# A change to a kernel

A Trainium2 kernel in raw Bass. Each change is traced through the code before it is run; then its result is given, and at the end why.

## The inputs

From the reference program:

~~~python
D_MODEL = 1024
BATCH = 1
SEQ = 512
DEPTH = 1
HEAD_DIM = 128
HEADS_PER_GROUP = 4
DILATION_GROUPS = ((128, 1), (512, 4), (2048, 16))
N_GROUPS = 3
ATT_WIDTH = HEADS_PER_GROUP * HEAD_DIM
QKV_WIDTH = N_GROUPS * ATT_WIDTH
BAND_BLOCK = 128
LRU_WIDTH = D_MODEL
LRU_BLOCKS = 16
LRU_BLOCK_DIM = LRU_WIDTH // LRU_BLOCKS
CONV_WIDTH = 4
LRU_C = 8.0
N_BRANCHES = 2
NORM_EPS = 1e-6
NEG_INF = -1e30
SPLIT_SIZES = (QKV_WIDTH, QKV_WIDTH, QKV_WIDTH, ATT_WIDTH, LRU_WIDTH, LRU_WIDTH, N_BRANCHES * D_MODEL)
IN_WIDTH = 3 * QKV_WIDTH + ATT_WIDTH + 2 * LRU_WIDTH + N_BRANCHES * D_MODEL
DEPTH_2 = 2
GRID_W = 64
CTX_LEN = 256
D_MIX = D_MODEL
N_MIXERS = 4
GROUP_W = D_MIX // N_MIXERS
N_PARTS = 10
D_IN = N_PARTS * GROUP_W
CONV_A_K = 31
DIFF_HEADS = 4
DIFF_DQK = GROUP_W // (2 * DIFF_HEADS)
DIFF_DV = 2 * DIFF_DQK
ROPE_HALF = DIFF_DQK // 2
ROPE_BASE = 10000.0
Q_BLOCK = 128
CHUNK = 128
SG_GROUPS = 4
SG_DIM = GROUP_W // SG_GROUPS
CONV_D_K = 3
D_FF = 4 * D_MODEL
def setup_inputs(seed=0):
    out = dict(first_inputs(seed))
    for name, value in second_inputs(seed + 1).items():
        if name != "x":
            out[name + "_2"] = value
    return out
def setup_inputs(seed=0):
    import zlib
    import numpy as np
    out = dict(_drawn_inputs(seed))
    spreads = {}
    factors = {'b_mod': 3.873,
     'g_pre': 3.011,
     'conv_b': 6.335,
     'b_rg': 60.387,
     'b_ig': 48.782,
     'g_post': 3.747,
     'conv_a_b_2': 8.0,
     'ln_a_g_2': 7.551,
     'ln_a_b_2': 64.0,
     'lam_q1_2': 4.619,
     'lam_k1_2': 6.512,
     'lam_q2_2': 8.0,
     'lam_k2_2': 8.0,
     'subln_g_2': 7.421,
     'sg_ln_g_2': 8.0,
     'sg_ln_b_2': 64.0,
     'sg_b_2': 7.877,
     'norm2_g_2': 4.059}
    for name, (base, spread) in spreads.items():
        noise = np.random.default_rng([zlib.crc32(name.encode()), seed]).standard_normal(out[name].shape)
        drawn = base * np.exp(spread * noise) if base else spread * noise
        out[name] = __import__('jax').numpy.asarray(drawn.astype(out[name].dtype))
    for name, factor in factors.items():
        out[name] = (out[name] * factor).astype(out[name].dtype)
    return out
~~~

## The kernel

This version passes the check below. Parts that the changes do not touch are left out, as marked.

~~~python
import math
from contextlib import ExitStack
import numpy as np
import concourse.bass as bass
from concourse import mybir
F32 = mybir.dt.float32
F32R = mybir.dt.float32r
ACT = mybir.ActivationFunctionType
ALU = mybir.AluOpType
AX_X = mybir.AxisListType.X
P = 128
D = 1024
KT = D // P
T = 512
# ... lines 15 to 19 left out
CW = 256
WF = KT * CW
L2 = 2
GW = 256
TAPS_A = 31
FF = 4096
NFB = FF // D
XPA = TX + 60
XPD = TX + 4
CONV_STEPS = 2 * TAPS_A
# ... lines 30 to 36 stand in the diff
C_MRG = C_GL + N_GL
C_PB = C_MRG + N_MRG
C_ATT = C_PB + N_PB
C_PA = C_ATT + 2 * N_ATT
C_WO = C_PA + N_PA
C_L = C_WO + N_WO
N_WIN, N_WOUT, N_FF = 10, 4, 8 * NFB
HANDED = (C_GL + 1, C_MRG + N_MRG + 1, C_ATT + 1)
N_L = N_WIN + N_WOUT + N_FF
N_CHUNKS = C_L + L2 * N_L
M1, M2 = 3 * KT, 6 * KT
# ... lines 48 to 67 stand in the diff
            take(C_L + N_WIN + N_WOUT + 8 * b + m_, 2 if m_ < 4 else 1)
    assert t == N_MV
    return slots
MV_SLOTS = mv_slots()
# ... lines 72 to 77 left out
VOFF, NV = {}, 0
for _n, _k in VECS:
    VOFF[_n] = (NV, _k)
    NV += _k
class Plan:
    def __init__(self, l):
        self.per = 5 if l == 0 else 4
        self.units = 4 * self.per
        self.cut = 3 * self.per
        self.u0 = 20 * l
        self.a, self.b = (6, 68) if l == 0 else (6, 65)
        self.v_t = 1
        self.mean, self.sums, self.spread, self.turn, self.mix = (53, 56, 57, 60, 62) if l == 0 else (44, 49, 52, 56, 59)
# ... lines 91 to 101 left out
class Map:
    def __init__(self, nc, base):
        self.nc, self.base = nc, ceil32(base)
    def at(self, name, shape, kb, dt=F32):
        n = 4
        for s in shape[1:]:
            n *= s
        assert self.base + int(kb * 1024) + n <= self.nc.sbuf_usable_end, name
        return self.nc.alloc_sbuf_tensor_at(name, list(shape), dt, offset=self.base + int(kb * 1024))
class Chain:
    def __init__(self, eng, sem):
        self.eng, self.sem, self.n = eng, sem, 0
    def link(self, ins):
        ins.then_inc(self.sem, 1)
# ... lines 116 to 130 stand in the diff
            sem(f"{name}_{x}") for x in ("scaled", "high", "shifted", "low"))
def tile(ap, i):
    return ap[:, bass.ds(i, 1), :].rearrange("p o t -> p (o t)")
def build(nc, wst, mst, cbt, vec, xin, cin, gst, cst, msk, rop, row, sgw, sgb, out):
    with ExitStack() as ctx:
# ... lines 136 to 147 stand in the diff
        mvc = m.at("mvc", [P, 2 * M2], 86.0625)
        consts = m.at("consts", [P, 4 * P], 86.5)
        ident, ones, perm = consts[:, 0:P], consts[:, P:2 * P], consts[:, 2 * P:3 * P]
        avg = consts[:, 3 * P:4 * P]
        small = m.at("small", [P, 512], 88.5)
        mask = m.at("mask", [P, 772], 90.5)
        hxh = m.at("hxh", [P, KT, T], 96, F32R)
        hxl = m.at("hxl", [P, KT, T], 112, F32R)
        def vcol(name, j=0, n=None):
            o, k = VOFF[name]
            return vecs[:, o + j:o + (k if n is None else j + n)]
        cols = [0]
        def scol(n):
# ... lines 161 to 168 stand in the diff
        sdx, rsx, sdq, rsq, epsc = scol(4), scol(4), scol(2), scol(2), scol(1)
        nmx, lsum, rsum = scol(2), scol(2), scol(2)
        mod2_0 = cols[0]
# ... lines 172 to 178 left out
        banks = ctx.enter_context(nc.psum_tensor("banks", [P, 8, 512], F32))
        acc = banks[:, 0:4, :].rearrange("p (c b) t -> p c (b t)", c=2)
        aux = banks[:, 4:8, :]
# ... lines 182 to 185 left out
        score = flat[:, 2560:4096]
        y_att = [flat[:, 2048 + 1024 * c:2048 + 1024 * c + TX] for c in range(2)]
# ... lines 188 to 193 stand in the diff
        gates = m.at("gates", [P, 2 * KT, T], 128)
        gate_a = gates[:, 0:KT, :]
        mv_sb = m.at("mv_sb", [P, D], 156)
        mix = gates[:, KT:2 * KT, :]
        uc = m.at("uc", [P, KT, T], 160)
# ... lines 199 to 202 left out
        r_, i_, tau, a_, z_, x_ = (lr[:, k, :] for k in range(6))
        wgate = m.at("wgate", [P, 2, 2 * P], 76)
        qkvg = m.at("qkvg", [P, 2 * N_ATT, T], 160)
        att = m.at("att", [P, 4, T], 76)
        vn = m.at("vn", [P, 12, P], 200)
        s_sb = m.at("s_sb", [P, 2, 768], 48)
        pt = m.at("pt", [P, 2, 768], 54)
        ath = m.at("ath", [P, 4, T], 160, F32R)
        atl = m.at("atl", [P, 4, T], 168, F32R)
        o32 = m.at("o32", [P, KT, T], 176)
        nsq = m.at("nsq", [P, KT, T], 160)
        nt_ = m.at("nt_", [P, 2, T], 192)
# ... lines 215 to 250 left out
        fxl = m.at("fxl", [P, KT, T], 160, F32R)
        fch = m.at("fch", [P, KT, TC], 176, F32R)
# ... lines 253 to 259 stand in the diff
        mv_loaded = [sem(f"mv_loaded{s}") for s in range(MV_RING)]
        mv_used, mv_half = sem("mv_used"), sem("mv_half")
        ld_c1, ld_c2 = sem("ld_c1"), sem("ld_c2")
        acc_ready = [sem(f"acc_ready{c}") for c in range(2)]
        acc_free = [sem(f"acc_free{c}") for c in range(2)]
        silu_c = sem("silu_c")
        mod_cols = sem("mod_cols")
        dve_step = sem("dve_step")
        qk_dram = [nc.dram_tensor(f"qk_parts{l}", (4, 2, P, TX), F32, kind="Internal").ap() for l in range(L2)]
        x_dram = [nc.dram_tensor(f"x_kept{l}", (P, KT, T), F32, kind="Internal").ap() for l in range(L2)]
        qk_kept = [sem(f"qk_kept{b}") for b in range(2)]
        x_kept = sem("x_kept")
        stacked = [sem(f"stacked{b}") for b in range(2)]
        x_back = [sem(f"x_back{b}") for b in range(2)]
        SX = Side(sem, "x_norm", T, aux[:, 3, 0:4], aux[:, 1, 0:T], sdx, rsx, ntx)
        SC = Side(sem, "c_norm", TC, aux[:, 0, 0:2], aux[:, 2, 0:TC], sdq, rsq, ntc)
        eps_set, coefs = sem("eps_set"), sem("coefs")
        ctx_part, x_part, ctx_free, x_free = (sem(x) for x in ("ctx_part", "x_part", "ctx_free", "x_free"))
        u_tap0 = sem("u_tap0")
        g_loaded = [sem(f"g_loaded{s}") for s in range(2)]
# ... lines 280 to 282 left out
        at_vt, at_vn, at_s, at_m, at_nm, at_e, at_p, at_t, at_pt, at_o, at_out = (
            sem(f"at_{x}") for x in ("vt", "vn", "s", "m", "nm", "e", "p", "t", "pt", "o", "out"))
# ... lines 285 to 288 left out
        ld_ctx, ld_vec = sem("ld_ctx"), sem("ld_vec")
# ... lines 290 to 295 left out
        m_mean, m_cen, m_sq, m_st, m_sd, m_rs, m_bc, m_t, m_fin, gelus = (
            sem(f"ln_{x}") for x in ("mean", "cen", "sq", "st", "sd", "rs", "bc", "t", "fin", "gelu"))
# ... lines 298 to 300 left out
        q_s, q_m, q_e, q_w, q_t, q_pt, q_o, q_on = (
            sem(f"diff_{x}") for x in ("s", "m", "e", "w", "t", "pt", "o", "on"))
        o_sq, o_var, o_sd, o_n, o_t = (sem(f"sub_{x}") for x in ("sq", "var", "sd", "n", "t"))
        sg_added = sem("sg_added")
# ... lines 305 to 311 stand in the diff
            n_ff.append(Norm(SX, True))
            c_mix.append(Norm(SC, True))
# ... lines 314 to 317 left out
        def attend(pe, hp):
            base = 8 * hp
            for c in range(2):
                pe.wait_ge(acc_free[c], C_ATT + (hp + 1) * N_ATT)
# ... lines 322 to 369 left out
        def attend_act(act, hp):
            base = 8 * hp
            def exps(u):
                act.wait_ge(at_nm, u + 1)
                act.activation(s_sb[:, u % 2, :], s_sb[:, u % 2, :], ACT.Exp, bias=nmx[:, u % 2:u % 2 + 1],
                               accum_out=lsum[:, u % 2:u % 2 + 1]).then_inc(at_e, 1)
# ... lines 376 to 422 left out
        def layer(pe, l, gemm, norm_sums, norm_spread, wait_low, weights, step):
# ... lines 424 to 426 left out
            nj = 6 if l == 0 else 4
# ... lines 428 to 444 left out
            def scores(v):
                h, j = v // p.per, v % p.per
                st = stack[h % 2]
# ... lines 448 to 671 left out
        def layer_act(act, l, split, norm_square, norm_root, norm_high, mod_shift):
# ... lines 673 to 760 left out
            def scaled(v):
# ... lines 762 to 764 left out
                for e in range(1 if j < 4 else 2):
                    ins = act.activation(onat[:, j + e, 64 * h:64 * h + 64], vals[:, 64 * e:64 * e + 64], ACT.Identity,
                                         scale=drs[:, z + 2 * e:z + 2 * e + 1])
# ... lines 768 to 923 left out
            if l == 0:
# ... lines 925 to 931 stand in the diff
                for k in range(KT):
                    norm_high(SX, n_mix[1], hxh, k, mod_shift(0, k, 0))
# ... lines 934 to 939 left out
        def layer_dve(dve, link, l, split, norm_inverse, norm_scale, modulate, modulation, coefficients):
# ... lines 941 to 943 left out
            nj = wx // P
# ... lines 945 to 958 left out
            def rotate(b):
                src, scale = qk[b], (QSCALE, 1.0)[b]
# ... lines 961 to 975 left out
            def conv(count):
                for _ in range(min(count, CONV_STEPS - taps[0])):
                    tap, c = taps[0] // 2, taps[0] % 2
# ... lines 979 to 982 left out
                    else:
                        dve.wait_ge(conv_step, CONV_STEPS * l + taps[0] - 1)
                        ins = dve.scalar_tensor_tensor(aconv[:, c, 0:wc], gpad[:, c, tap:tap + wc], w,
# ... lines 986 to 988 left out
            for j in range(5):
                n = base + j
                if j == 1:
                    dve.wait_ge(pads, l + 1)
                    for c in range(2):
                        dve.wait_ge(acc_free[c], n + 1)
                        for o, d, w in ((0, 15, T), (T, T + 45, TC))[:2 if two else 1]:
                            ins = dve.tensor_tensor(gpad[:, c, d:d + w], av[:, c, o:o + w], sigt[:, c, o:o + w], ALU.mult)
# ... lines 997 to 1160 left out
            def residual(t, c, part, segs, done):
                for z in segs:
# ... lines 1163 to 1165 left out
                    ins = dve.scalar_tensor_tensor(x_, acc[:, c, o:o + w], small[:, bass.ds(2 * t + g0, 1)], x_,
# ... lines 1167 to 1199 left out
            def ff(b, end=False):
                for i in range(2):
                    for s in range(2):
                        n = 8 * b + (base + 2 * i + s)
                        for c in range(2):
# ... lines 1205 to 1211 left out
                            ins = dve.tensor_tensor(fxl[:, t, :], fsq[:, c, 0:T], fxh[:, t, :].bitcast(F32), ALU.subtract)
                            if two:
                                ins = dve.tensor_tensor(fcl[:, t, :], fsq[:, c, T:TX], fch[:, t, :].bitcast(F32),
# ... lines 1215 to 1218 left out
                for i in range(4):
# ... lines 1220 to 1240 left out
                    if end and two and i == 2:
                        ff_modulation(b, 7)
                        dve.wait_ge(mv_used, N_MV)
            for b in range(NFB):
                ff(b, end=(b == NFB - 1))
        @block.sync
        def _(sync):
# ... lines 1248 to 1263 stand in the diff
                else:
                    sync.wait_ge(x_done, KT)
                sync.dma_start(x_dram[l], xT[:]).then_inc(x_kept, 16)
# ... lines 1267 to 1289 left out
            def bring_back(l, part):
# ... lines 1291 to 1293 left out
                sync.dma_start(xT[:, k, :], x_dram[l][:, k, :]).then_inc(x_back[part], 16)
                if part and l == 0:
                    sync.dma_start(cT[:], cin).then_inc(x_back[1], 16)
            for n in range(N_CHUNKS):
                if n == C_L + N_WIN + N_WOUT:
                    sync.wait_ge(y_lo, KT)
                    sync.dma_start(rows[:], row[1]).then_inc(ld_rows[1], 16)
                    sync.dma_start(rope[:], rop).then_inc(ld_rope[1], 16)
                l, j = divmod(n - C_L, N_L)
                if l >= 0 and j == 0:
# ... lines 1304 to 1310 stand in the diff
                if l >= 0 and j == 3:
                    keep_qk(l, 1)
# ... lines 1313 to 1317 left out
            for k in range(KT):
                sync.wait_ge(x_done, KT + k + 1)
                sync.dma_start(out[:, k, :], xT[:, k, :]).then_inc(stored, 16)
            sync.wait_ge(stored, 16 * KT)
        @block.gpsimd
        def _(pool):
# ... lines 1324 to 1330 stand in the diff
                    pool.wait_ge(SC.shifted, KT * q.m + k + 1)
                    pool.tensor_tensor(hcl[:, k, :], ntc[:, k % 3, :], hch[:, k, :].bitcast(F32), ALU.subtract
                                       ).then_inc(SC.low, 1)
# ... lines 1334 to 1340 stand in the diff
            pool.wait_ge(atl_done, 4)
            pool.dma_start(cT[:], cin).then_inc(ld_ctx, 16)
            add_square(SX, n_post, nsq, 1)
# ... lines 1344 to 1367 left out
        def _(pe):
            def gemm(n, s, rhs, first=False, ready=None, between={}, order=tuple(range(KT)), at=None):
                weights(n)
                steps = [(k, c) for k in order for c in range(2)] if ready else \
                    [(k, c) for c in range(2) for k in order]
                for k, c in steps:
# ... lines 1374 to 1387 stand in the diff
                pe.wait_ge(d.squared, KT * (q.i + 1))
                for j in range(d.nj):
                    last = pe.matmul(d.st[:, j:j + 1], sq[:, slot, j * P:(j + 1) * P], ones[:, 0:1], start=False,
                                     stop=True, skip_group_check=True)
                last.then_inc(d.summed, 1)
# ... lines 1393 to 1396 left out
                                     start=True, stop=True)
                last.then_inc(d.spread, 1)
# ... lines 1399 to 1409 stand in the diff
                        last = pe.matmul(o, w[:, k, c, :], r[part][:, k, :],
                                         start=(k == order[0] and w is wh and part == 0),
# ... lines 1412 to 1422 stand in the diff
                    pe.wait_ge(lru_ri, 2 * j)
                for g in range(2):
                    last = pe.matmul(aux[:, 1 + g, :], wgate[:, j % 2, g * P:(g + 1) * P], tile(uc, j),
# ... lines 1426 to 1428 left out
            for j in range(N_PB):
                gemm(C_PB + j, j % 2, [(bh, bl, 0, T)], at=own_bank,
                     ready=None if j else lambda k: pe.wait_ge(lru_lo, k + 1))
            for hp in range(2):
# ... lines 1433 to 1445 stand in the diff
                    if c < 2:
                        pe.wait_ge(acc_free[c], n)
# ... lines 1448 to 1454 left out
                    last.then_inc(pa_ready if c < 2 else acc_ready[c % 2], 1)
# ... lines 1456 to 1477 left out
            for l in range(L2):
                layer(pe, l, gemm, norm_sums, norm_spread, wait_low, weights, step)
            norm_sums(SX, n_fin, nsqf)
            norm_spread(SX, n_fin)
# ... lines 1482 to 1500 stand in the diff
                act.wait_ge(d.summed, q.i + 1)
                act.activation(d.sd, d.st, ACT.Sqrt, bias=epsc, scale=1.0 / D).then_inc(d.rooted, 1)
            def norm_high(d, q, hi, k, shift):
                act.wait_ge(d.scaled, KT * q.m + k + 1)
                act.activation(hi[:, k, :], d.nt[:, k % 3, :], ACT.Identity, bias=shift).then_inc(d.high, 1)
                if d is SC:
                    act.wait_ge(d.high, KT * q.m + k + 1)
                    act.activation(d.nt[:, k % 3, :], d.nt[:, k % 3, :], ACT.Identity, bias=shift).then_inc(d.shifted, 1)
# ... lines 1509 to 1542 stand in the diff
                    for c in range(2):
                        act.wait_ge(acc_ready[c], 2 * i + s + C_GL + 1)
                        act.activation(tile(sg, 4 * i + 2 * s + c), own_bank(s, c), ACT.Silu
# ... lines 1546 to 1548 left out
            def merged(j):
                for c in range(2):
                    act.wait_ge(acc_ready[c], C_MRG + j + 1)
                    if j == N_MRG - 1:
                        act.wait_ge(mv_used, MV_SLOTS[C_MRG - 1][-1] + 1)
# ... lines 1554 to 1628 left out
            for l in range(L2):
                layer_act(act, l, split, norm_square, norm_root, norm_high, mod_shift)
        @block.vector
        def _(dve):
# ... lines 1633 to 1648 stand in the diff
                        if t > M1:
                            dve.wait_ge(mv_half, t - M1)
                        dve.scalar_tensor_tensor(out, w, 1.0, c2[:, 0], ALU.mult, ALU.mult,
                                                 accum_out=mvc[:, col:col + 1]).then_inc(mv_half, 1)
                        dve.scalar_tensor_tensor(w, w, 1.0, c2[:, 1], ALU.mult, ALU.mult,
                                                 accum_out=mvc[:, col + 1:col + 2]).then_inc(mv_used, 1)
            def norm_inverse(d, q):
                dve.wait_ge(d.rooted, q.i + 1)
                dve.reciprocal(d.rs, d.sd).then_inc(d.inverted, 1)
            def norm_scale(d, q, src, k, scale):
                if k == 0:
                    dve.wait_ge(d.spread, q.i + 1)
                if k >= 3:
                    dve.wait_ge(d.low, KT * q.m + k - 2)
                dve.scalar_tensor_tensor(d.nt[:, k % 3, :], src[:, k, :], scale, d.bc, ALU.mult, ALU.mult
                                         ).then_inc(d.scaled, 1)
            def norm_low(d, q, hi, lo, k, shift):
                dve.wait_ge(d.high, KT * q.m + k + 1)
                dve.scalar_tensor_tensor(lo[:, k, :], d.nt[:, k % 3, :], shift, hi[:, k, :].bitcast(F32),
                                         ALU.add, ALU.subtract).then_inc(d.low, 1)
# ... lines 1669 to 1679 left out
            def coefficients(l):
                link(dve.tensor_tensor(mod2, mvc[:], vcol(f"ada_b{l}"), ALU.add))
                for i, g in enumerate(("n1g", "n2g")):
                    o = 2 * KT * (3 * i + 1)
# ... lines 1684 to 1696 stand in the diff
            link(dve.tensor_tensor(l_z, l_z, l_e, ALU.mult))
            link(dve.tensor_tensor(l_z2, l_z, l_z, ALU.mult))
            link(dve.tensor_scalar(l_q, l_z2, 1.0 / 19, None, ALU.mult))
            for d in range(17, 1, -2):
                link(dve.scalar_tensor_tensor(l_q, l_q, 1.0 / d, l_z2, ALU.add, ALU.mult))
            link(dve.scalar_tensor_tensor(l_q, l_q, 1.0, l_z, ALU.add, ALU.mult))
# ... lines 1703 to 1744 stand in the diff
                dve.wait_ge(lru_ta, 2 * j + 2)
                link(dve.tensor_tensor(z_, a_, a_, ALU.mult))
                dve.scalar_tensor_tensor(z_, z_, 1.0, tau, ALU.add, ALU.mult).then_inc(lru_z, 1)
# ... lines 1748 to 1753 left out
                dve.tensor_tensor(tile(bl, j), x_, tile(bh, j).bitcast(F32), ALU.subtract).then_inc(lru_lo, 1)
            split(C_MRG + N_MRG + 1)
            for i in range(0, N_PB // 2):
                for s in range(2):
                    for c in range(2):
                        dve.wait_ge(acc_ready[c], 2 * i + s + C_PB + 1)
                        g = tile(gates, 4 * i + (KT + 2 * s + c))
                        dve.tensor_tensor(g, own_bank(s, c), g, ALU.mult).then_inc(acc_free[c], 1)
                    split(2 * i + s + C_PB + 2)
                    modulation(MV_SLOTS[2 * i + s + C_PB])
            for hp in range(2):
                n0 = C_ATT + hp * N_ATT
                for i in range(0, N_ATT // 2 - 1):
                    for s in range(2):
                        n = 2 * i + s + n0
# ... lines 1769 to 1784 stand in the diff
                dve.tensor_tensor(atl[:, k, :], att[:, k, :], ath[:, k, :].bitcast(F32), ALU.subtract
                                  ).then_inc(atl_done, 1)
            for j in range(N_PA):
                for c in range(4):
                    t = 4 * j + c
                    dve.wait_ge(pa_ready if c < 2 else acc_ready[c % 2], 2 * j + c + 1 if c < 2 else C_PA + j + 1)
                    ins = dve.tensor_tensor(nt_[:, t % 2, :], acc[:, c % 2, 0:T], gate_a[:, t, :], ALU.mult)
                    ins.then_inc(pa_free if c < 2 else acc_free[c % 2], 1)
                    dve.wait_ge(pa_free if c < 2 else acc_free[c % 2], 2 * j + c + 1 if c < 2 else C_PA + j + 1)
                    dve.tensor_tensor(mix[:, t, :], mix[:, t, :], nt_[:, t % 2, :], ALU.add).then_inc(mix_done, 1)
# ... lines 1795 to 1798 left out
            for j in range(N_WO):
                n = C_WO + j
                for c in range(2):
                    dve.wait_ge(SX.squared, KT * n_post.i + 2 * j + c + 1)
# ... lines 1803 to 1806 left out
                if j == 1:
                    norm_inverse(SC, c_mix[0])
                if j == 2:
                    modulate(SC, c_mix[0], cT, hch, hcl, 0, 1, turns=range(4, KT + 1))
            norm_inverse(SX, n_post)
            dve.wait_ge(SX.spread, n_post.i + 1)
            for k in range(KT + 1):
                if k < KT:
                    if k > 1:
                        dve.wait_ge(x_done, k - 1)
                    dve.scalar_tensor_tensor(nt_[:, k % 2, :], o32[:, k, :], r1[:, k:k + 1], SX.bc, ALU.mult, ALU.mult
# ... lines 1818 to 1839 left out
def layout(inp):
# ... lines 1841 to 1844 left out
    for hp in range(2):
# ... lines 1846 to 1862 left out
    cbt = [np.broadcast_to(r, (P, D)) for r in (inp["c"][0], inp["c_2"][0], inp["c_ctx_2"])]
# ... lines 1864 to 1879 left out
    gst = np.zeros((KT, P, 2, P), np.float32)
# ... lines 1881 to 1897 left out
def tables():
    ident = np.eye(P, dtype=np.float32)
    ones = np.ones((P, P), np.float32)
# ... lines 1901 to 1904 left out
    cst = np.concatenate([ident, ones, perm, np.full((P, P), 1.0 / GW, np.float32)], 1)
# ... lines 1906 to 1911 left out
    msk = np.concatenate([band, np.zeros((P, 1)), g1, g2], 1).astype(np.float32)
# ... lines 1913 to 1922 left out
    data = layout(inputs)
# ... lines 1924 to 1933 left out
~~~

## The check

Each version is built for the chip and then run in the instruction-level simulator with its race detector on. The run must end, and the outputs must be finite and agree with the reference within bounds. A version can fail by a data race, a semaphore race, a deadlock, NaN or inf, wrong values, a read of memory that it has not written, or a refusal by the build. The simulator fills memory that was never written with NaN and refuses most reads of bytes that still belong to an earlier tile.

## Change 1, to the kernel above

~~~diff
--- before.py
+++ after.py
@@ -30,7 +30,6 @@
 QSCALE = 32 ** -0.5
 W_IN_ORDER = (0, 1, 2, 3, 4, 6, 5, 8, 9, 7)
 Y_ORDER = (4, 5, 6, 7, 0, 1, 2, 3)
-N_SMALL = 3 * 16
 N_U, N_GL, N_MRG, N_PB, N_ATT, N_PA, N_WO = 4, 4, 8, 4, 10, 2, 4
 C_U = 0
 C_GL = C_U + N_U
@@ -48,20 +47,25 @@
 N_MV = M1 + L2 * M2
 MV_RING = 3
 W_RING = 3
+N_FIRST = 3
+def w_place(n):
+    return n if n < 5 else n % W_RING
+def mv_tile(t):
+    return t // 2 + (0 if t % 2 else KT) if t < 2 * KT else t
 def mv_slots():
     slots, t = {}, 2 * KT
     def take(n, count):
         nonlocal t
         slots[n] = range(t, t + count)
         t += count
-    for n in range(C_U, C_U + N_U):
-        take(n, 2)
     for n in range(C_GL, C_GL + N_GL):
         take(n, 3)
     for n in range(C_PB, C_PB + N_PB):
         take(n, 3)
     for n in range(C_ATT, C_ATT + N_ATT - 2):
         take(n, 3)
+    for n in range(C_ATT + N_ATT, C_ATT + 2 * N_ATT - 2):
+        take(n, 1)
     assert t == M1 + M2
     for b in range(NFB):
         for m_ in range(8):
@@ -116,15 +120,16 @@
         self.n += 1
         self.eng.wait_ge(self.sem, self.n)
 class Norm:
-    def __init__(self, side, modulates):
-        self.i, self.m = side.norms, side.modulating
+    def __init__(self, side, modulates, added=True):
+        self.i, self.m, self.a = side.norms, side.modulating, (KT - 2) * side.adding
         side.norms += 1
         side.modulating += modulates
+        side.adding += added
 class Side:
     def __init__(self, sem, name, w, st, bc, sd, rs, nt):
         self.w, self.nj = w, w // P
         self.st, self.bc, self.sd, self.rs, self.nt = st, bc, sd, rs, nt
-        self.norms = self.modulating = 0
+        self.norms = self.modulating = self.adding = 0
         self.squared, self.added, self.summed, self.rooted, self.inverted, self.spread = (
             sem(f"{name}_{x}") for x in ("squared", "added", "summed", "rooted", "inverted", "spread"))
         self.scaled, self.high, self.shifted, self.low = (
@@ -136,12 +141,16 @@
         m = Map(nc, nc.sbuf_base)
         def sem(name):
             return ctx.enter_context(nc.semaphore(name))
-        raw = [m.at(f"raw{s}", [P, WF], 8 * s) for s in range(W_RING)]
-        wlo = [m.at(f"wlo{s}", [P, WF], 8 * s, F32R) for s in range(W_RING)]
-        whi = [m.at(f"whi{s}", [P, WF], 24 + 8 * s, F32R) for s in range(2)]
+        places = (0, 8, 16, 136, 192)
+        raw = [m.at(f"raw{s}", [P, WF], kb) for s, kb in enumerate(places)]
+        wlo = [m.at(f"wlo{s}", [P, WF], kb, F32R) for s, kb in enumerate(places)]
+        whi = [m.at(f"whi{s}", [P, WF], kb, F32R) for s, kb in enumerate((24, 32, 40, 144))]
+        raw_f = m.at("raw_f", [P, N_FIRST, WF], 0)
+        wlo_f = m.at("wlo_f", [P, N_FIRST, WF], 0, F32R)
+        whi_f = m.at("whi_f", [P, N_FIRST, WF], 24, F32R)
         c2b = m.at("c2b", [P, 2, D], 40)
         mvr = m.at("mvr", [P, MV_RING, D], 48)
-        c1b = m.at("c1b", [P, D], 176)
+        c1b = m.at("c1b", [P, D], 200)
         xT = m.at("xT", [P, KT, T], 60)
         cT = m.at("cT", [P, KT, TC], 76)
         vecs = m.at("vecs", [P, NV], 84)
@@ -161,8 +170,7 @@
             cols[0] += n
             return small[:, cols[0] - n:cols[0]]
         mod1 = scol(24)
-        a1, r1 = scol(8), scol(8)
-        sp0 = cols[0]
+        a1, a1_0, r1 = scol(8), scol(8), scol(8)
         sp, nsp = scol(8), scol(8)
         l_abs, l_e, l_z, l_z2, l_q, l_m = (scol(8) for _ in range(6))
         varc, sdc, rsc = scol(8), scol(8), scol(8)
@@ -188,6 +196,8 @@
         mv_ps = aux[:, 1:3, :].rearrange("p a b -> p (a b)")
         ps_st = aux[:, 3, 0:16]
         def own_bank(n, c):
+            if n in (2, 3):
+                return aux[:, 2 * c + n - 2, :]
             return acc[:, c, T * (n % 2):T * (n % 2) + T]
         auxf = aux.rearrange("p a b -> p (a b)")
         bcast = aux[:, 1:3, :].rearrange("p a b -> p (a b)")
@@ -253,7 +263,11 @@
         fcl = m.at("fcl", [P, KT, TC], 184, F32R)
         relu = m.at("relu", [P, 2, TX], 192)
         fsq = m.at("fsq", [P, 2, TX], 198)
-        ld_small = sem("ld_small")
+        ld_const, ld_mask = sem("ld_const"), sem("ld_mask")
+        ld_x = [sem(f"ld_x{i}") for i in range(2)]
+        w_first = [sem(f"w_first{k}") for k in range(4)]
+        first_hi, first_lo = sem("first_hi"), sem("first_lo")
+        w_next = [sem(f"w_next{s}") for s in range(2)]
         w_loaded = [sem(f"w_loaded{s}") for s in range(W_RING)]
         w_hi = sem("w_hi")
         w_lo = sem("w_lo")
@@ -305,7 +319,7 @@
         f_relu, f_hi, f_sq, f_lo = (sem(f"ff_{x}") for x in ("relu", "hi", "sq", "lo"))
         qk_hi, qk_lo = sem("qk_hi"), sem("qk_lo")
         stored = sem("stored")
-        n_pre, n_post = Norm(SX, True), Norm(SX, False)
+        n_pre, n_post = Norm(SX, True, added=False), Norm(SX, False)
         n_mix, n_ff, c_mix, c_ff = [], [], [], []
         for l in range(L2):
             n_mix.append(Norm(SX, True))
@@ -925,7 +939,7 @@
                 for c in range(2):
                     act.wait_ge(x_free, c + 1)
                     if c:
-                        act.wait_ge(SX.added, (KT - 2) * n_mix[1].i + 1)
+                        act.wait_ge(SX.added, n_mix[1].a + 1)
                     act.activation(nsq3[:, 1 if c else KT - 2, :], xT[:, KT - 2 + c, :], ACT.Square).then_inc(SX.squared, 1)
                 norm_root(SX, n_mix[1])
                 act.wait_ge(coefs, 3)
@@ -1248,16 +1262,26 @@
             def load_mv(t):
                 if t >= MV_RING:
                     sync.wait_ge(mv_used, t - MV_RING + 1)
-                sync.dma_start(mvr[:, t % MV_RING, :], mst[t]).then_inc(mv_loaded[t % MV_RING], 16)
+                sync.dma_start(mvr[:, t % MV_RING, :], mst[mv_tile(t)]).then_inc(mv_loaded[t % MV_RING], 16)
             def load_w(n):
-                if n >= W_RING:
-                    sync.wait_ge(acc_ready[1], n - W_RING + 1)
+                sync.wait_ge(acc_ready[1], n - W_RING + 1)
                 sync.dma_start(raw[n % W_RING][:], wst[n]).then_inc(w_loaded[n % W_RING], 16)
             for t in range(2 * KT):
                 load_mv(t)
-                if t in (7, 11):
-                    load_w(t // 4 - 1)
-            load_w(2)
+                if t % 2:
+                    if t > 8:
+                        sync.wait_ge(first_hi, t // 2 - 3)
+                    f = slice(CW * (t // 2), CW * (t // 2) + CW)
+                    sync.dma_start(raw_f[:, :, f], wst[0:N_FIRST, :, f].rearrange("n p f -> p n f")).then_inc(w_first[t // 2 % 4], 16)
+            for n in (N_FIRST, N_FIRST + 1):
+                sync.dma_start(raw[n][:], wst[n]).then_inc(w_next[n - N_FIRST], 16)
+            sync.wait_ge(acc_ready[1], N_FIRST)
+            sync.dma_start(raw[5 % W_RING][:], wst[5]).then_inc(w_loaded[5 % W_RING], 16)
+            for v in range(2):
+                sync.dma_start(c2b[:, v, :], cbt[1 + v]).then_inc(ld_c2, 16)
+            for j in range(2):
+                sync.dma_start(wgate[:, j, :], gst[j]).then_inc(g_loaded[j], 16)
+            sync.dma_start(mask[:], msk).then_inc(ld_mask, 16)
             def keep_x(l):
                 if l:
                     sync.wait_ge(x_free, 2)
@@ -1304,7 +1328,7 @@
                     keep_x(l)
                 for t in MV_SLOTS.get(n, ()):
                     load_mv(t)
-                if n + W_RING < N_CHUNKS:
+                if 5 < n + W_RING < N_CHUNKS:
                     load_w(n + W_RING)
                 if l >= 0 and j == 2:
                     keep_qk(l, 0)
@@ -1324,7 +1348,7 @@
             def add_square(d, q, sq, k):
                 pool.wait_ge(d.squared, KT * q.i + k + 1)
                 if k > 1:
-                    pool.wait_ge(d.added, (KT - 2) * q.i + k - 1)
+                    pool.wait_ge(d.added, q.a + k - 1)
                 pool.tensor_tensor(sq[:, 0, :], sq[:, 0, :], sq[:, k, :], ALU.add).then_inc(d.added, 1)
             def context_low(q, turns=range(KT)):
                 for k in turns:
@@ -1334,7 +1358,6 @@
             def add_squares(d, q, sq):
                 for k in range(1, KT - 1):
                     add_square(d, q, sq, k)
-            add_squares(SX, n_pre, nsq)
             pool.wait_ge(at_out, 16)
             pool.dma_start(rope[:], rop).then_inc(ld_rope[0], 16)
             pool.dma_start(rows[:], row[0]).then_inc(ld_rows[0], 16)
@@ -1374,14 +1397,14 @@
                     if (c, k) in between:
                         between[c, k]()
                     if k == order[0] and not first:
-                        pe.wait_ge(acc_free[c], n if at is None or n in HANDED else n - 1)
+                        pe.wait_ge(acc_free[c], n if at is None or n in HANDED else n - 3 if n < 6 else n - 1)
                     if ready and c == 0:
                         ready(k)
                     last = step(n, s, k, c, rhs, order, at and (lambda r: at(n, c)))
                     if k == order[-1]:
                         last.then_inc(acc_ready[c], 1)
             def norm_sums(d, q, sq, slot=KT - 1):
-                pe.wait_ge(d.added, (KT - 2) * (q.i + 1))
+                pe.wait_ge(d.added, q.a + KT - 2)
                 for j in range(d.nj):
                     pe.matmul(d.st[:, j:j + 1], sq[:, 0, j * P:(j + 1) * P], ones[:, 0:1], start=(j == 0), stop=False,
                               skip_group_check=True)
@@ -1399,11 +1422,11 @@
             def wait_low(d, q, k):
                 pe.wait_ge(d.low, KT * q.m + k + 1)
             def weights(n):
-                pe.wait_ge(w_hi, n + 1)
-                pe.wait_ge(w_lo, n + 1)
+                pe.wait_ge(w_hi, n + 1 - N_FIRST)
+                pe.wait_ge(w_lo, n + 1 - N_FIRST)
             def step(n, s, k, c, rhs, order=(0, KT - 1), at=None):
                 wh = whi[s][:].rearrange("p (k c f) -> p k c f", k=KT, f=P)
-                wl = wlo[n % W_RING][:].rearrange("p (k c f) -> p k c f", k=KT, f=P)
+                wl = wlo[w_place(n)][:].rearrange("p (k c f) -> p k c f", k=KT, f=P)
                 for w, part in ((wh, 0), (wh, 1), (wl, 0)):
                     for r in rhs:
                         o = at(r) if at else acc[:, c, r[2]:r[2] + r[3]]
@@ -1412,11 +1435,25 @@
                                          stop=(k == order[-1] and w is wl))
                 return last
             HX = [(hxh, hxl, 0, T)]
-            pe.wait_ge(ld_small, N_SMALL)
-            norm_sums(SX, n_pre, nsq)
+            pe.wait_ge(ld_const, 16)
+            for k in range(KT):
+                pe.wait_ge(SX.squared, k + 1)
+                for j in range(SX.nj):
+                    last = pe.matmul(SX.st[:, j:j + 1], nsq[:, k, j * P:(j + 1) * P], ones[:, 0:1],
+                                     start=(k == 0 and j == 0), stop=(k == KT - 1), skip_group_check=True)
+            last.then_inc(SX.summed, 1)
             norm_spread(SX, n_pre)
-            for n in range(C_MRG):
-                gemm(n, n % 2, HX, first=(n < 2), ready=None if n else lambda k: wait_low(SX, n_pre, k), at=own_bank)
+            for k in range(KT):
+                pe.wait_ge(first_lo, k + 1)
+                wait_low(SX, n_pre, k)
+                for n in range(N_FIRST):
+                    for c in range(2):
+                        last = step(n, n, k, c, HX, at=lambda r: own_bank(n, c))
+                        if k == KT - 1:
+                            last.then_inc(acc_ready[c], 1)
+            gemm(N_FIRST, N_FIRST, HX, first=True, at=own_bank)
+            for n in range(N_FIRST + 1, C_MRG):
+                gemm(n, n % 2, HX, at=own_bank)
             for j in range(N_MRG):
                 pe.wait_ge(g_loaded[j % 2], 16 * (j // 2) + 16)
                 if j:
@@ -1433,13 +1470,12 @@
                 for i in range(0, N_ATT // 2):
                     for s in range(2):
                         gemm(C_ATT + hp * N_ATT + 2 * i + s, s, HX, at=own_bank)
-                pe.wait_ge(mv_used, M1 + M2)
+                pe.wait_ge(mv_used, MV_SLOTS[C_ATT + (hp + 1) * N_ATT - 3][-1] + 1)
                 attend(pe, hp)
             pe.wait_ge(atl_done, 4)
             for j in range(N_PA):
                 n = C_PA + j
-                pe.wait_ge(w_hi, n + 1)
-                pe.wait_ge(w_lo, n + 1)
+                weights(n)
                 wh = whi[n % 2][:].rearrange("p (k c f) -> p k c f", k=4, f=P)
                 wl = wlo[n % W_RING][:].rearrange("p (k c f) -> p k c f", k=4, f=P)
                 for c in range(4):
@@ -1482,19 +1518,18 @@
         @block.scalar
         def _(act):
             act.dma_start(c1b[:], cbt[0]).then_inc(ld_c1, 16)
+            act.dma_start(consts[:], cst).then_inc(ld_const, 16)
+            for i in range(2):
+                act.dma_start(xT[:, 4 * i:4 * i + 4, :], xin[:, 4 * i:4 * i + 4, :]).then_inc(ld_x[i], 16)
             act.dma_start(vecs[:], vec).then_inc(ld_vec, 16)
-            act.dma_start(xT[:], xin).then_inc(ld_small, 16)
-            act.dma_start(consts[:], cst).then_inc(ld_small, 16)
-            act.dma_start(mask[:], msk).then_inc(ld_small, 16)
-            for j in range(2):
-                act.dma_start(wgate[:, j, :], gst[j]).then_inc(g_loaded[j], 16)
-            for v in range(2):
-                act.dma_start(c2b[:, v, :], cbt[1 + v]).then_inc(ld_c2, 16)
             def split(n):
-                act.wait_ge(w_loaded[n % W_RING], 16 * (n // W_RING) + 16)
-                if n > 1:
-                    act.wait_ge(acc_ready[1], n - 1)
-                act.activation(whi[n % 2][:], raw[n % W_RING][:], ACT.Copy).then_inc(w_hi, 1)
+                if n < 5:
+                    act.wait_ge(w_next[n - N_FIRST], 16)
+                else:
+                    act.wait_ge(w_loaded[n % W_RING], 16 * ((n - 5) // W_RING) + 16)
+                if n > N_FIRST:
+                    act.wait_ge(acc_ready[1], n - 1 if n > 5 else n - 3)
+                act.activation(whi[n % 2 if n > N_FIRST else n][:], raw[w_place(n)][:], ACT.Copy).then_inc(w_hi, 1)
             def norm_square(d, src, sq, k):
                 act.activation(sq[:, k, :], src[:, k, :], ACT.Square).then_inc(d.squared, 1)
             def norm_root(d, q):
@@ -1509,34 +1544,47 @@
             def mod_shift(part, k, z):
                 o = mod2_0 + 2 * (3 * KT * part + k) + z
                 return small[:, o:o + 1]
+            def first_high(k):
+                f = slice(CW * k, CW * k + CW)
+                act.wait_ge(w_first[k % 4], 16 * (k // 4) + 16)
+                act.activation(whi_f[:, :, f], raw_f[:, :, f], ACT.Copy).then_inc(first_hi, 1)
+            def mod_column(k):
+                act.wait_ge(mv_used, 2 * k + 1)
+                act.activation(a1[:, k:k + 1], mvc[:, KT + k:KT + k + 1], ACT.Identity, bias=a1_0[:, k:k + 1],
+                               scale=vcol("g_pre", k, 1)).then_inc(mod_cols, 1)
+                act.wait_ge(mv_used, 2 * k + 2)
+                act.activation(mod1[:, k:k + 1], mvc[:, k:k + 1], ACT.Identity, bias=vcol("b_mod", k, 1)
+                               ).then_inc(mod_cols, 1)
             act.wait_ge(ld_c1, 16)
             act.activation(c1b[:], c1b[:], ACT.Silu).then_inc(silu_c, 1)
-            act.wait_ge(ld_small, N_SMALL)
+            for k in range(KT):
+                act.wait_ge(ld_x[k // 4], 16)
+                norm_square(SX, xT, nsq, k)
+            act.wait_ge(eps_set, 1)
+            norm_root(SX, n_pre)
+            first_high(0)
             act.wait_ge(ld_vec, 16)
+            act.wait_ge(eps_set, 2)
+            mod_column(0)
             for k in range(KT):
-                norm_square(SX, xT, nsq, k)
-            for s in range(2):
-                split(s)
+                if k + 1 < KT:
+                    first_high(k + 1)
+                    mod_column(k + 1)
+                act.wait_ge(mod_cols, 2 * k + 2)
+                norm_high(SX, n_pre, hxh, k, mod1[:, k:k + 1])
+            split(N_FIRST)
+            for n in range(N_U):
+                for c in range(2):
+                    t = 2 * n + c
+                    act.wait_ge(acc_ready[c], n + 1)
+                    act.activation(tile(uc, t), own_bank(n, c), ACT.Identity, bias=vcol("conv_b", t, 1),
+                                   scale=vcol("conv_w", 4 * t, 1)).then_inc(u_tap0, 1)
+                if n in (0, 2):
+                    split(4 + n // 2)
             act.activation(l_abs, vcol("lru"), ACT.Abs).then_inc(lru_e, 1)
             act.wait_ge(lru_e, 1)
             act.activation(l_e, l_abs, ACT.Exp, scale=-1.0).then_inc(lru_e, 1)
-            act.wait_ge(eps_set, 1)
-            norm_root(SX, n_pre)
-            act.wait_ge(mod_cols, 1)
-            for k in range(KT):
-                norm_high(SX, n_pre, hxh, k, mod1[:, k:k + 1])
-            for i in range(0, N_U // 2):
-                for s in range(2):
-                    for c in range(2):
-                        t = 2 * s + c
-                        act.wait_ge(acc_ready[c], 2 * i + s + 1)
-                        act.activation(tile(uc, 4 * i + t), own_bank(s, c), ACT.Identity,
-                                       bias=vecs[:, bass.ds(4 * i + (VOFF["conv_b"][0] + t), 1)],
-                                       scale=vecs[:, bass.ds(16 * i + (VOFF["conv_w"][0] + 4 * t), 1)]
-                                       ).then_inc(u_tap0, 1)
-                    split(2 * i + s + 2)
             act.wait_ge(ld_c2, 32)
-            act.wait_ge(mv_used, M1)
             act.activation(c2b[:], c2b[:], ACT.Silu).then_inc(silu_c, 1)
             for i in range(0, N_GL // 2):
                 for s in range(2):
@@ -1633,16 +1681,18 @@
             chain = Chain(dve, dve_step)
             link = chain.link
             def split(n):
-                r = n % W_RING
-                dve.wait_ge(w_hi, n + 1)
-                dve.tensor_tensor(wlo[r][:], raw[r][:], whi[n % 2][:].bitcast(F32), ALU.subtract).then_inc(w_lo, 1)
+                r = w_place(n)
+                dve.wait_ge(w_hi, n + 1 - N_FIRST)
+                dve.tensor_tensor(wlo[r][:], raw[r][:], whi[n % 2 if n > N_FIRST else n][:].bitcast(F32), ALU.subtract
+                                  ).then_inc(w_lo, 1)
             def modulation(tiles, out=mv_ps):
                 for t in tiles:
                     r = t % MV_RING
                     dve.wait_ge(mv_loaded[r], 16 * (t // MV_RING) + 16)
                     if t < M1:
+                        col = mv_tile(t)
                         dve.scalar_tensor_tensor(mvr[:, r, :], mvr[:, r, :], 1.0, c1b[:], ALU.mult, ALU.mult,
-                                                 accum_out=mvc[:, t:t + 1]).then_inc(mv_used, 1)
+                                                 accum_out=mvc[:, col:col + 1]).then_inc(mv_used, 1)
                     else:
                         col = 2 * ((t - M1) % M2)
                         w, c2 = mvr[:, r, :], c2b[:]
@@ -1684,13 +1734,50 @@
                     dve.scalar_tensor_tensor(coef[i], mod2[:, o:o + 2 * KT], 1.0, vcol(f"{g}{l}"), ALU.add, ALU.mult
                                              ).then_inc(coefs, 1)
                     dve.wait_ge(coefs, 2 * l + i + 1)
+            def first_low(k):
+                f = slice(CW * k, CW * k + CW)
+                dve.wait_ge(first_hi, k + 1)
+                dve.tensor_tensor(wlo_f[:, :, f], raw_f[:, :, f], whi_f[:, :, f].bitcast(F32), ALU.subtract
+                                  ).then_inc(first_lo, 1)
             dve.memset(epsc, EPS).then_inc(eps_set, 1)
             for c in range(2):
                 dve.memset(lam_p[:, c:c + 1], 0.0).then_inc(f_sq, 1)
             dve.wait_ge(silu_c, 1)
-            modulation(range(2 * KT))
-            for s in range(2):
-                split(s)
+            modulation(range(4))
+            dve.wait_ge(ld_vec, 16)
+            dve.scalar_tensor_tensor(a1_0, vcol("b_mod", KT, KT), 1.0, vcol("g_pre"), ALU.add, ALU.mult).then_inc(eps_set, 1)
+            norm_inverse(SX, n_pre)
+            first_low(0)
+            for k in range(KT):
+                dve.wait_ge(mod_cols, 2 * k + 1)
+                norm_scale(SX, n_pre, xT, k, a1[:, k:k + 1])
+                if k == 0:
+                    first_low(1)
+                elif k + 1 < KT:
+                    modulation((2 * k + 2,))
+                norm_low(SX, n_pre, hxh, hxl, k, mod1[:, k:k + 1])
+                if 0 < k < KT - 1:
+                    modulation((2 * k + 3,))
+                    first_low(k + 1)
+            split(N_FIRST)
+            def convolved(n):
+                for c in range(2):
+                    t = 2 * n + c
+                    dve.wait_ge(u_tap0, t + 1)
+                    for tap in range(1, 4):
+                        o = tile(uc, t)[:, tap:T]
+                        ins = dve.scalar_tensor_tensor(o, own_bank(n, c)[:, 0:T - tap], vcol("conv_w", 4 * t + tap, 1), o,
+                                                       ALU.mult, ALU.add)
+                        if tap < 3:
+                            link(ins)
+                        else:
+                            ins.then_inc(acc_free[c], 1)
+            convolved(0)
+            split(4)
+            convolved(1)
+            convolved(2)
+            split(5)
+            convolved(3)
             dve.wait_ge(lru_e, 2)
             link(dve.tensor_scalar(l_z2, l_e, 2.0, None, ALU.add))
             link(dve.reciprocal(l_z, l_z2))
@@ -1703,42 +1790,14 @@
             link(dve.tensor_scalar(l_m, vcol("lru"), -8.0, 0.0, ALU.mult, ALU.max))
             link(dve.scalar_tensor_tensor(sp, l_q, 16.0, l_m, ALU.mult, ALU.add))
             dve.tensor_scalar(nsp, sp, -1.0, None, ALU.mult).then_inc(lru_sp, 1)
-            dve.wait_ge(ld_vec, 16)
-            dve.wait_ge(mv_used, 2 * KT)
-            link(dve.tensor_tensor(mod1[:, 0:2 * KT], mvc[:, 0:2 * KT], vcol("b_mod", 0, 2 * KT), ALU.add))
-            dve.scalar_tensor_tensor(a1, mod1[:, KT:2 * KT], 1.0, vcol("g_pre"), ALU.add, ALU.mult
-                                     ).then_inc(mod_cols, 1)
-            norm_inverse(SX, n_pre)
-            dve.wait_ge(mod_cols, 1)
-            for k in range(KT + 1):
-                if k < KT:
-                    norm_scale(SX, n_pre, xT, k, a1[:, k:k + 1])
-                if k > 0:
-                    norm_low(SX, n_pre, hxh, hxl, k - 1, mod1[:, k - 1:k])
-            for i in range(N_U // 2):
-                for s in range(2):
-                    for c in range(2):
-                        t = 2 * s + c
-                        dve.wait_ge(u_tap0, 4 * i + t + 1)
-                        for tap in range(1, 4):
-                            o = tile(uc, 4 * i + t)[:, tap:T]
-                            ins = dve.scalar_tensor_tensor(
-                                o, own_bank(s, c)[:, 0:T - tap], vecs[:, bass.ds(16 * i + (VOFF["conv_w"][0] + 4 * t + tap), 1)],
-                                o, ALU.mult, ALU.add)
-                            if tap < 3:
-                                link(ins)
-                            else:
-                                ins.then_inc(acc_free[c], 1)
-                    split(2 * i + s + 2)
-                    modulation(MV_SLOTS[2 * i + s])
-            dve.wait_ge(mv_used, M1)
-            link(dve.tensor_tensor(mod1[:, 2 * KT:3 * KT], mvc[:, 2 * KT:3 * KT], vcol("b_mod", 2 * KT, KT), ALU.add))
-            dve.tensor_tensor(r1, mod1[:, 2 * KT:3 * KT], vcol("g_post"), ALU.mult).then_inc(mod_cols, 1)
             dve.wait_ge(silu_c, 2)
             for i in range(0, N_GL // 2):
                 for s in range(2):
                     split(2 * i + s + C_GL + 2)
                     modulation(MV_SLOTS[2 * i + s + C_GL], mv_sb[:])
+            dve.wait_ge(mv_used, M1)
+            link(dve.tensor_tensor(mod1[:, 2 * KT:3 * KT], mvc[:, 2 * KT:3 * KT], vcol("b_mod", 2 * KT, KT), ALU.add))
+            dve.tensor_tensor(r1, mod1[:, 2 * KT:3 * KT], vcol("g_post"), ALU.mult).then_inc(mod_cols, 1)
             for j in range(N_MRG):
                 if j:
                     split(C_MRG + j + 1)
@@ -1769,16 +1828,17 @@
                         dve.wait_ge(acc_ready[1], n + 1)
                         dve.tensor_copy(tile(qkvg, 4 * i + 2 * s + 1), own_bank(n, 1)).then_inc(acc_free[1], 1)
                         split(n + 2)
-                        if hp == 0:
-                            modulation(MV_SLOTS[n])
+                        modulation(MV_SLOTS[n])
                 n = n0 + N_ATT - 2
                 dve.wait_ge(acc_ready[1], n + 1)
                 dve.tensor_copy(qkvg[:, 2 * (N_ATT - 2) + 1, :], own_bank(n, 1)).then_inc(acc_free[1], 1)
                 split(n + 2)
                 split(n + 3)
-                if hp == 0:
+                if hp:
                     dve.wait_ge(mv_used, M1 + M2)
                     coefficients(0)
+                else:
+                    dve.wait_ge(ld_mask, 16)
                 attend_dve(dve, link, hp)
             for k in range(4):
                 dve.wait_ge(ath_done, k + 1)
~~~

### Trace

1. Hunks in order.
- Constants: `N_SMALL` goes. `w_place`, `mv_tile` and `N_FIRST` arrive. `mv_slots` drops U and adds one tile for each of the first eight chunks of the second attention half.
- `Norm`/`Side`: the `added` count becomes a separate base `q.a`.
- Memory: `raw`/`wlo` get places 0, 8, 16, 136, 192 and `whi` gets 24, 32, 40, 144. `raw_f`/`wlo_f` sit at 0, `whi_f` at 24, `c1b` moves to 200, and `a1_0` is new in `small`.
- PSUM: `own_bank` puts n 2 and 3 in `aux`.
- Semaphores: `ld_const`, `ld_mask`, `ld_x`, `w_first`, `first_hi`, `first_lo`, `w_next`.
- Sync: interleaved first loads, and later loads of `c2b`, `wgate` and `mask`.
- Pool: the pre-norm adds are removed.
- PE: a shared k loop for chunks 0 to 2, new free counts, and a new wait before `attend`.
- ACT: `first_high`, `mod_column`, a new prologue.
- DVE: `first_low`, `convolved`, an interleaved prologue, and `modulation` in both halves.

2. Tile counts. Modulation tiles 0..15 are the prologue. GL takes 16..27, PB 28..39, the first attention half 40..63 and the second 64..71. The total is 72 = M1 + M2, so the assert holds. `mv_tile` maps t=0 to 0, t=1 to 8, t=2 to 1 and t=3 to 9. `mvc[:, k]` is therefore filled by t=2k and `mvc[:, KT + k]` by t=2k+1.

3. Which wait does each column need? `mod_column` first waits `mv_used` 2k+1 and reads `mvc[:, KT+k]`. By step 2 that column comes from t=2k+1, whose increment gives 2k+2. This needs another look at the map: `t // 2 + (0 if t % 2 else KT)` adds KT for even t. So t=0 gives 8 and t=1 gives 0. Step 2 had the two swapped. Column KT+k comes from t=2k at count 2k+1, and column k from t=2k+1 at count 2k+2. Both waits match their data.

4. Are the first weight loads safe? `raw_f` is 24 KiB at 0 and `whi_f` covers 24..48. `c2b` at 40..48 is loaded only after `sync.wait_ge(acc_ready[1], N_FIRST)`, when chunks 0 to 2 are finished. `w_first[k % 4]` is reused for k=4 at t=9 after `first_hi` reaches 1, and for k=7 at t=15 after 4. Each increment is thus seen before its slot's next DMA.

5. PSUM in the opening. Chunks 0 and 1 use banks 0,2 and 1,3. Chunk 2 uses 4,6 and chunk 3 uses 5,7. The norm's `bc` is bank 5 and `st` is bank 7. `gemm(3)` follows `wait_low` for k=7, by which time every `norm_scale` has read bank 5. `gemm(4)` waits `acc_free` 1, chunk 0's convolution. `gemm(5)` is in `HANDED` and waits 5. These agree.

6. Weight counts. `split(3)`, `split(4)` and `split(5)` bring `w_hi` to 1, 2, 3, and `weights(n)` waits n-2. Chunk 5 waits `w_loaded[2]` at 16 and chunk 8 at 32. `split(4)` overwrites `whi[0]` after `acc_ready[1]` reaches 1. No disagreement.

7. Can the two interleaved prologues wait on each other? The increments come from these places.
- `mv_used` for t < M1 rises once per tile, only in DVE's `modulation`.
- `SX.high` rises only in ACT's `norm_high`.

DVE runs `modulation(range(4))`, giving `mv_used` = 4. Then k=0: wait `mod_cols` 1, `norm_scale(0)`, `first_low(1)`, and `norm_low(0)` waits `SX.high` 1.

ACT runs `first_high(0)` and `mod_column(0)` (counts 1 and 2). At k=0 it runs `first_high(1)`, `mod_column(1)` (counts 3 and 4, both present) and `norm_high(0)`, so `SX.high` = 1. DVE passes `norm_low(0)`.

8. Trip k=1. DVE waits `mod_cols` 3 (met), runs `norm_scale(1)`, then `modulation((2 * k + 2,))`, which is tile 4, so `mv_used` = 5. Next comes `norm_low(1)`, whose `dve.wait_ge(d.high, KT * q.m + k + 1)` needs `SX.high` 2. Only after it comes `modulation((2 * k + 3,))`, tile 5.

ACT at k=1 runs `first_high(2)`, then `mod_column(2)`. Its first wait, `mv_used` 5, passes. Its second, `act.wait_ge(mv_used, 2 * k + 2)` with k=2, needs 6. `norm_high(1)` stands after that call in the same loop body.

ACT therefore needs tile 5, which DVE processes after `norm_low(1)`. DVE needs `norm_high(1)`, which ACT issues after `mod_column(2)`. `mv_used` stays at 5 and `SX.high` at 1. No other printed line raises either in this phase, and both instruction streams are in order, so every schedule stops here.

9. Does sync supply anything that changes this? Tile 5 is loaded once `mv_used` reaches 3, so its data is present. Only the consumer is stuck. PE waits for `SX.low` 2 and cannot help.

10. Later places, briefly. `mvr` spans 48..60, while `s_sb` is at 48..54 and `pt` at 54..60. Tile 64 is loaded at n=30 after `mv_used` 62 and after `load_w(32)` waited `acc_ready[1]` 30. That count is chunk 29, which precedes `attend(pe, 0)`. Tile 64 goes to slot 1, bytes 52..56, and nothing printed orders that DMA against the first half's attention. This is a second fault, a data race, but much further on.

11. Weighing. The circular wait at k=1 is certain and comes in the opening norm, before any chunk's matmul finishes. The overlap in `mvr` would need execution to reach attention. The forecast is a deadlock between the scalar and vector engines.

Verdict before the run: it deadlocks (chance of passing: 2 in 100).

### Result

The version read memory that it had not written, or went out of bounds.

~~~text
RuntimeError: Attempt to read data for sbuf tensor whi0_59 (id: 16) accessed memory that's potentially conflicting with
  - whi_f_65 (line 114, 
~~~

## Trying a fix

The message says a read of `whi0_59` (id 16) met bytes held by `whi_f_65`; 114 is that second tensor's line, and the text is cut there. `first_high` writes chunks 0 to 2 through `whi_f` at 24 KiB. The opening PE loop calls `step(n, n, k, c, HX, ...)`, and `step` reads `whi[s]`, a separate tensor over the same bytes. The added `whi_f` set this off. `wlo[w_place(n)]` makes the same slip against `wlo_f`. The read must use the tensors written, and `step` is where both are chosen. Two further faults lie behind it. The circular wait of step 8 stands; tile 2k+3 must precede `norm_low(k)`. The race of step 10 stands too: tile 64 needs chunk 30 finished, which follows `attend(pe, 0)`.

~~~diff
--- before.py
+++ after.py
@@ -1327,4 +1327,6 @@
                 if l >= 0 and j == 0:
                     keep_x(l)
+                if n == C_ATT + N_ATT:
+                    sync.wait_ge(acc_ready[1], n + 1)
                 for t in MV_SLOTS.get(n, ()):
                     load_mv(t)
@@ -1426,6 +1428,6 @@
                 pe.wait_ge(w_lo, n + 1 - N_FIRST)
             def step(n, s, k, c, rhs, order=(0, KT - 1), at=None):
-                wh = whi[s][:].rearrange("p (k c f) -> p k c f", k=KT, f=P)
-                wl = wlo[w_place(n)][:].rearrange("p (k c f) -> p k c f", k=KT, f=P)
+                wh = (tile(whi_f, n) if n < N_FIRST else whi[s][:]).rearrange("p (k c f) -> p k c f", k=KT, f=P)
+                wl = (tile(wlo_f, n) if n < N_FIRST else wlo[w_place(n)][:]).rearrange("p (k c f) -> p k c f", k=KT, f=P)
                 for w, part in ((wh, 0), (wh, 1), (wl, 0)):
                     for r in rhs:
@@ -1755,8 +1757,7 @@
                     first_low(1)
                 elif k + 1 < KT:
-                    modulation((2 * k + 2,))
+                    modulation((2 * k + 2, 2 * k + 3))
                 norm_low(SX, n_pre, hxh, hxl, k, mod1[:, k:k + 1])
                 if 0 < k < KT - 1:
-                    modulation((2 * k + 3,))
                     first_low(k + 1)
             split(N_FIRST)
~~~

Chunks 0 to 2 are now read through the tensors that hold them, with the same layout. Tiles 2k+2 and 2k+3 both precede `norm_low(k)`, so `mod_column(k + 1)` can finish; the total stays 16. The wait for 31 is the one `load_w(33)` makes next, and of the loads it newly holds back only tile 64, which DVE uses only after its own wait for `acc_ready[1]` 31, so it adds no cycle. The main risk is left out: the place of `ntx` beside 192 to 204 KiB, and the waits on `mod_cols`, whose total rose to 17. Chance of passing: 66 in 100.

The patched version failed with a data race.

~~~text
RaceCondition: Single-core race (core 0)
READ(ntx_96) without proper synchronization with prior op WRITE(raw4_53) that updates w_next1 to 16, but this READ only waited on w_next1 >= 0. The prior op is SDMA packets on HWDGE queue of SP (qSPDynamicHW) engines 0,1,2,3,4,5,6,7,8,9,10,11,12,13,14,15 (#25 on engine 0).
Prior Instruction I-187 :  SP DMACopy out=[dt.float32@raw4_53_set:[[2048, 128], [1, 2048]]] in=[dt.float32@in_wst_set+1048576:[[2048, 128], [1, 2048]]] queue=qSPDynamicHW mode=Copy oob_is_err=True cce_op=AluOpType.bypass single_packet=False ant_dge_precooked=True  update:S[w_next1]+=16
Current Instruction I-12294 : ACT Activation wait:S[x_norm_scaled]>=6 out=[dt.float32r@hxh_76_set+2560:[[4096, 128], [1, 512]]] in=[dt.float32@ntx_96_set+1024:[[1536, 128], [1, 512]], dt.float32@small_74_set+5:[[512, 128], [1, 1]], 1, 0] func=ActivationFunctionType.Identity  update:S[x_norm_high]++1
~~~

### A second try, on top of the first

The first fault and the circular wait are gone: the opening passes its first PE reads and step 8's stop and fails at k = 5. Another overlap that they hid now shows. Place 4 is 192 KiB, and `raw4_53` takes 8 KiB there; the message has `ntx_96` on the same bytes. The ACT read is `norm_high` at k = 5: `x_norm_scaled` 6, slot 5 % 3 = 2, element 1024, output 5 * 512 = 2560. Sync sends chunk 4's weights through `w_next[1]` right after the opening's tile loop, whose waits reach only `mv_used` 13 and `first_hi` 4, while the norm still uses `ntx`. The added place 192 with its unguarded load set it off. The load needs `SX.low` at KT: `norm_low(7)` is the last reader, and each `norm_high` precedes its `norm_low`. The line of `ntx` is left out, so a wait is safer than another place.

~~~diff
--- before.py
+++ after.py
@@ -1275,4 +1275,6 @@
                     sync.dma_start(raw_f[:, :, f], wst[0:N_FIRST, :, f].rearrange("n p f -> p n f")).then_inc(w_first[t // 2 % 4], 16)
             for n in (N_FIRST, N_FIRST + 1):
+                if n > N_FIRST:
+                    sync.wait_ge(SX.low, KT)
                 sync.dma_start(raw[n][:], wst[n]).then_inc(w_next[n - N_FIRST], 16)
             sync.wait_ge(acc_ready[1], N_FIRST)
~~~

`SX.low` reaches 8 only after every scaled tile has been read, so the DMA no longer meets `ntx`. It cannot stall: all tile and piece loads are issued before the wait, and `raw[3]` goes out first. The next wait, `acc_ready[1]` at 3, needs `SX.low` 8 anyway. Counts are unchanged. What remains is whatever left-out lines put at 136 to 152 or 192 to 204 KiB, and the left-out waits on shared semaphores. Chance of passing: 66 in 100.

The patched version passed the check.

The last run confirms that, with both patches, nothing the check looks for remains; the patched version was not run on a chip. The wait on `SX.low` cures the race on `ntx`. It gives up the overlap of chunk 4's load with the rest of the opening norm. Another place for `raw[4]` could keep it only if it is clear of `ntx` and of everything else in use then, and the left-out lines do not let that be settled here. Neither the first patch's `modulation` hunk nor its wait at chunk 30 was tested alone.

## Why change 1 failed

The simulator refuses most reads of bytes that still belong to an earlier tile, and it goes by the tensor that wrote them. Before the change the split and the PE both used `whi[n % 2]` and `wlo[n % W_RING]`, so writer and reader shared a tensor.

By the code's arithmetic the refused read takes the right bytes: same dtype, 8 KiB per slice, and ordered through `first_hi` and `first_lo`. Only the checker objects to it. The failing version would still hang at k=1 (not run), and a chip would stop there too, since the cycle of semaphore waits is in the code.

The second run showed a fault of another kind. A DMA into bytes that other engines still use must be ordered after their last use, here by the wait on `SX.low`. Before the change the weight ring ended at 24 KiB, so no weight load reached those bytes. A chip has this race as well: nothing there holds the DMA back until the norm has finished.

The trace in hindsight. Step 4 missed the refused read. It added up `raw_f` and `whi_f` as byte ranges and did not ask under which name the PE reads them. `wh = whi[s][:]` with s=0, beside the writer's `whi_f[:, :, f]`, showed it before the run. It also left out `raw[4]` at 192, whose load has no wait of its own. The place of `ntx` is in a left-out line, so the trace could only have marked that load as open.

Step 9, "PE waits for `SX.low` 2 and cannot help", overlooked that a PE waiting there has already run the k=0 matmuls of chunks 0 to 2. The refused read therefore comes before the hang, and the forecast of a deadlock named the wrong first failure.

The cycle in steps 7 and 8 recounts correctly: `mv_used` 5 against 6, `SX.high` 1 against 2. The patched version does not have it, because tiles 2k+2 and 2k+3 are both processed before `norm_low(k)`.

Step 10's overlap also recounts: tile 64, slot 1, 52 to 56 KiB against `s_sb` and `pt`. The patched version orders it with a wait for `acc_ready[1]` at 31. No run showed either fault. Step 2's swapped map was already corrected in step 3.

To carry over. When a change lays a new combined tensor over the bytes of existing ones, check, for this simulator, that the same tensor, or a view of it, wrote the bytes that each read takes. When it gives a buffer a new place, ask who still uses those bytes and what holds the first load back. Before ranking a hang first, list what the other engines have already executed when it sets in.
